# mLSTM layer over 256 tokens with seven-product split-precision matrix multiplications

A Trainium2 kernel in Tile, and a series of changes to it. Each change is traced through the code, then its result is given.

The kernel normalizes 256 tokens, projects them, runs eight gated mLSTM heads and projects the result back onto the residual. Each float32 operand of the projections and of the heads' score and value products is split into a high and a low float32r part, and `matmul3` adds three products per pair in PSUM. Chunks listed in `FAST` use seven block products (`P1` to `P7`) in place of eight, the other chunks use four plain steps, and `combine` forms both column blocks from the seven banks. Weights stream through the `wraw` slots by DMA from the sync engine, and the splits are shared between the Scalar and Vector engines. Convolution, gate and head work waits in `queue` as closures that `pump` issues between projection steps, while the generated semaphores follow the tile accesses in program order.

## The inputs

The reference program's inputs, by name, type and shape:

~~~text
x: float32 [1, 256, 4096]
norm_w: float32 [1, 4096]
a_w_in: float32 [1, 4096, 16400]
a_conv_w: float32 [1, 4, 4096]
a_conv_b: float32 [1, 4096]
a_gate_b: float32 [1, 2, 8]
a_out_norm_w: float32 [1, 4096]
a_w_out: float32 [1, 4096, 4096]
b_w_in: float32 [0, 4096, 11360]
b_cmp_pe: float32 [0, 2, 32, 128]
b_cmp_wk: float32 [0, 4096, 128]
b_cmp_wv: float32 [0, 4096, 128]
b_q_norm_w: float32 [0, 128]
b_k_norm_w: float32 [0, 3, 128]
b_w_out: float32 [0, 4096, 4096]
c_w_in: float32 [0, 4096, 10752]
c_conv_w: float32 [0, 4, 5376]
c_conv_b: float32 [0, 5376]
c_w_a: float32 [0, 16, 336, 336]
c_b_a: float32 [0, 5376]
c_w_x: float32 [0, 16, 336, 336]
c_b_x: float32 [0, 5376]
c_lambda: float32 [0, 5376]
c_w_out: float32 [0, 5376, 4096]
d_w_in: float32 [0, 4096, 20480]
d_q_norm_w: float32 [0, 128]
d_k_norm_w: float32 [0, 128]
d_w_out: float32 [0, 2048, 4096]
~~~

## The kernel

This version passes the check below.

~~~python
from collections import deque
from contextlib import ExitStack
import numpy as np
import concourse.bass as bass
import concourse.tile as tile
from concourse import mybir
from concourse._compat import with_exitstack
from concourse.masks import make_identity
F32 = mybir.dt.float32
F32R = mybir.dt.float32r
I32 = mybir.dt.int32
AF = mybir.ActivationFunctionType
OP = mybir.AluOpType
PSUM = bass.MemoryType.PSUM
DRAM = bass.MemoryType.DRAM
P = 128
D = 4096
T = 256
NT = T // P
KT = D // P
HEADS = 8
DQK = 256
DV = 512
QK = HEADS * DQK
INNER = HEADS * DV
CONV = 4
EPS = 1e-6
NEG = -1e30
NB = 512
CK = 4
NCH = KT // CK
HK = 2
WARM = 8
NG = 2 * HEADS
GQ = NG + DQK
RAW = HK * (NG + NB)
FAST = {"x": (0, 2, 4, 6), "y": (0, 2, 4, 6)}
TAGS = ("P1", "P3", "P2", "P5", "P7", "P6", "P4")
STEPS = (("load", "11"), ("use", "11", "P1"), ("load", "12"), ("add", "11", "12"), ("gap",),
         ("load", "22"), ("add", "12", "22"), ("use", "11", "P5"), ("add", "11", "22"), ("use", "22", "P3"), ("gap",),
         ("use", "12", "P7"), ("load", "21"), ("use", "11", "P6"), ("use", "21", "P2"), ("add", "21", "11"), ("gap",),
         ("use", "21", "P4"), ("gap",))
O_V, O_OG, O_Z, O_G = 2 * QK, 2 * QK + INNER, 2 * QK + 2 * INNER, 2 * QK + 3 * INNER
def block_pairs():
    pairs = []
    for h in range(HEADS):
        if h:
            pairs.append(("qkv", h, [(h * DQK, DQK), (QK + h * DQK, DQK)], [(O_V + h * DV, DV)]))
        pairs.append(("oz", h, [(O_OG + h * DV, DV)], [(O_Z + h * DV, DV)]))
    return pairs
@with_exitstack
def mlstm_layer(ctx: ExitStack, tc: tile.TileContext, x, xT, norm_w, w_first, w_in, conv_w, conv_b, gate_b,
                out_norm_w, w_out, out):
    nc = tc.nc
    const = ctx.enter_context(tc.tile_pool(name="const", bufs=1))
    lhs_pool = ctx.enter_context(tc.tile_pool(name="lhs", bufs=1))
    wpool = ctx.enter_context(tc.tile_pool(name="wpool", bufs=4))
    rawpool = ctx.enter_context(tc.tile_pool(name="rawpool", bufs=6))
    work = ctx.enter_context(tc.tile_pool(name="work", bufs=1))
    small = ctx.enter_context(tc.tile_pool(name="small", bufs=1))
    ps_acc = ctx.enter_context(tc.tile_pool(name="ps_acc", bufs=1, space=PSUM))
    ps_m = ctx.enter_context(tc.tile_pool(name="ps_m", bufs=1, space=PSUM))
    dram = ctx.enter_context(tc.tile_pool(name="dram", bufs=1, space=DRAM))
    def misc(name, shape):
        return ps_m.tile(shape, F32, name=name, tag="m")
    ones = const.tile([P, P], F32, name="ones")
    nc.vector.memset(ones, 1.0)
    one = const.tile([P, 1], F32, name="one")
    nc.scalar.activation(one, ones[:, :1], AF.Copy)
    idle = misc("idle", [P, P])
    for _ in range(WARM):
        nc.tensor.matmul(idle, ones, ones, start=True, stop=True)
    ident = const.tile([P, P], F32, name="ident")
    make_identity(nc, ident)
    tri = const.tile([P, P], F32, name="tri")
    nc.gpsimd.memset(tri, 1.0)
    nc.gpsimd.affine_select(out=tri, in_=tri, compare_op=OP.is_ge, fill=0.0, base=0,
                            pattern=[[1, P]], channel_multiplier=-1)
    maskT = const.tile([P, T], F32, name="maskT")
    nc.gpsimd.memset(maskT, 0.0)
    nc.gpsimd.affine_select(out=maskT, in_=maskT, compare_op=OP.is_ge, fill=NEG, base=0, pattern=[[1, T]],
                            channel_multiplier=-1)
    nid = const.tile([HEADS, HEADS], F32R, name="nid")
    nc.vector.tensor_scalar(nid, ident[:HEADS, :HEADS], -1.0, None, op0=OP.mult)
    onesr = const.tile([P, 2], F32R, name="onesr")
    nc.vector.tensor_copy(onesr, ones[:, :2])
    nw = const.tile([P, KT], F32, name="nw")
    nc.sync.dma_start(nw, norm_w)
    cw = const.tile([P, CONV, 2 * QK // P], F32, name="cw")
    cb = const.tile([P, 2 * QK // P], F32, name="cb")
    onw = const.tile([P, KT], F32, name="onw")
    gb = const.tile([P, 2 * HEADS], F32, name="gb")
    def load_params():
        nc.sync.dma_start(cw, conv_w)
        nc.sync.dma_start(cb, conv_b)
        nc.sync.dma_start(onw, out_norm_w)
        nc.sync.dma_start(gb, bass.AP(tensor=gate_b.tensor, offset=gate_b.offset, ap=[[0, P], [1, 2 * HEADS]]))
    def big(name, shape, dtype=F32):
        return work.tile(shape, dtype, name=name, tag="big", bufs=4)
    def rsqrt(dst, src, n, tag, eng=nc.vector):
        r = small.tile([P, n], F32, name=f"rs_r_{tag}", tag=f"rs_r{n}", bufs=1)
        t = small.tile([P, n], F32, name=f"rs_t_{tag}", tag=f"rs_t{n}", bufs=1)
        i = small.tile([P, n], I32, name=f"rs_i_{tag}", tag=f"rs_i{n}", bufs=1)
        nc.vector.tensor_scalar(i, src.bitcast(I32), 1, None, op0=OP.logical_shift_right)
        nc.vector.tensor_scalar(r.bitcast(I32), i, -1.0, float(0x5F3759DF), op0=OP.mult, op1=OP.add)
        for it in range(3):
            eng.tensor_mul(t, r, r)
            eng.tensor_mul(t, t, src)
            eng.tensor_scalar(t, t, -0.5, 1.5, op0=OP.mult, op1=OP.add)
            eng.tensor_mul(dst if it == 2 else r, t, r)
    def split(hi, lo, src):
        nc.scalar.activation(hi, src, AF.Copy)
        nc.vector.tensor_sub(lo, src, hi.bitcast(F32))
    def matmul3(ps, a, b, first=True, last=True):
        nc.tensor.matmul(ps, a[0], b[0], start=first, stop=False)
        nc.tensor.matmul(ps, a[0], b[1], start=False, stop=False)
        nc.tensor.matmul(ps, a[1], b[0], start=False, stop=last)
    def operand(name, src):
        n = src.shape[-1]
        hi = wpool.tile([P, HK * NB], F32R, name=f"wh_{name}", tag="whi")[:, :n]
        lo = wpool.tile([P, HK * NB], F32R, name=f"wl_{name}", tag="wlo")[:, :n]
        split(hi, lo, src)
        return hi, lo
    def wide_operand(name, src, n):
        tags = (("v0", "v1"), ("cA", "cB"))[n % 2]
        hi, lo = (work.tile([P, RAW], F32R, name=f"w{i}_{name}", tag=tag)[:, :src.shape[-1]]
                  for i, tag in enumerate(tags))
        split(hi, lo, src)
        return hi, lo
    def source(w, off, n):
        return bass.AP(tensor=w.tensor, offset=w.offset + off, ap=[[n, P], [1, n]])
    def load(name, w, off, n):
        raw = rawpool.tile([P, RAW], F32, name=f"w_{name}", tag="wraw")[:, :n]
        nc.sync.dma_start(raw, source(w, off, n))
        return raw
    def bank(name, tag):
        return ps_acc.tile([P, NB], F32, name=name, tag=tag)
    queue = deque()
    def pump(n=1):
        for _ in range(n):
            if queue:
                queue.popleft()()
    rstd = const.tile([P, NT], F32, name="rstd")
    rstdB = const.tile([P, T], F32, name="rstdB")
    ss_part = const.tile([P, NT, 4], F32, name="ss_part")
    def row_squares(t, c):
        xr = big(f"xr_{t}_{c}", [P, D // 4])
        nc.sync.dma_start(xr, x[t * P:(t + 1) * P, c * (D // 4):(c + 1) * (D // 4)])
        nc.scalar.activation(xr, xr, AF.Square, accum_out=ss_part[:, t, c:c + 1])
    def row_stats():
        ss = const.tile([P, NT], F32, name="ss")
        nc.vector.reduce_sum(ss, ss_part, axis=mybir.AxisListType.X)
        nc.vector.tensor_scalar(ss, ss, 1.0 / D, EPS, op0=OP.mult, op1=OP.add)
        rsqrt(rstd, ss, NT, "row")
        diag = big("diag", [P, T])
        pr = misc("pr", [P, T])
        for t in range(NT):
            nc.vector.tensor_scalar(diag[:, t * P:(t + 1) * P], ident, rstd[:, t:t + 1], None, op0=OP.mult)
        nc.tensor.matmul(pr, ones, diag, start=True, stop=True)
        nc.vector.tensor_copy(rstdB, pr)
    lhs, lhs_of = {}, {}
    def build(c, src, of):
        if c in FAST[of]:
            flat = lhs_pool.tile([P, 2 * 7 * HK * P], F32R, name=f"lhs_{of}_{c}", tag=f"lhs{c}")
            L = flat.rearrange("p (two s j t) -> p two s j t", two=2, s=7, j=HK)
            rows = flat.rearrange("p (two k t) -> p two k t", two=2, t=P)
            a11, a12, a21, a22 = (src[:, j * HK:(j + 1) * HK, t * P:(t + 1) * P]
                                  for t, j in ((0, 0), (0, 1), (1, 0), (1, 1)))
            F = big(f"F_{of}_{c}", [P, 4, HK, P])
            def sums():
                nc.vector.tensor_sub(F[:, 0], a21, a22)
                nc.vector.tensor_sub(F[:, 3], a21, a11)
            def more():
                nc.vector.tensor_sub(F[:, 1], a11, F[:, 0])
                nc.vector.tensor_sub(F[:, 2], a12, F[:, 1])
            def plain():
                split(rows[:, 0, :CK], rows[:, 1, :CK], src[:, :, :P])
                split(rows[:, 0, CK:CK + HK], rows[:, 1, CK:CK + HK], a22)
            def split_sums():
                split(rows[:, 0, CK + HK:], rows[:, 1, CK + HK:], F.rearrange("p s j t -> p (s j) t"))
                names = ("P1", "P2", "P4", "P5", "P6", "P3", "P7")
                lhs[c] = {s: [[L[:, part, i, j, :] for part in range(2)] for j in range(HK)]
                          for i, s in enumerate(names)}
                lhs_of[c] = of
            return [sums, more, plain, split_sums]
        flat = lhs_pool.tile([P, 2 * 3 * CK * P], F32R, name=f"lhs_{of}_{c}", tag=f"lhs{c}")
        L = flat.rearrange("p (two s j t) -> p two s j t", two=2, s=3, j=CK)
        F = big(f"F_{of}_{c}", [P, CK, P])
        def plain():
            nc.vector.tensor_sub(F, src[:, :, :P], src[:, :, P:])
            split(L[:, 0, 0], L[:, 1, 0], src[:, :, :P])
        def rest():
            split(L[:, 0, 1], L[:, 1, 1], src[:, :, P:])
            split(L[:, 0, 2], L[:, 1, 2], F)
            lhs[c] = {s: [[L[:, part, i, j, :] for part in range(2)] for j in range(CK)]
                      for i, s in enumerate(("T0", "T1", "D"))}
            lhs_of[c] = of
        return [plain, rest]
    def build_x(c):
        src = big(f"xn_{c}", [P, CK, T])
        def scaled():
            nc.sync.dma_start(src, xT[:, c * CK:(c + 1) * CK, :])
            for j in range(CK):
                nc.scalar.activation(src[:, j, :], src[:, j, :], AF.Copy, scale=nw[:, c * CK + j:c * CK + j + 1])
            nc.vector.tensor_mul(src, src, rstdB.unsqueeze(1).to_broadcast([P, CK, T]))
        return [scaled] + lazy(lambda: build(c, src, "x"), 4 if c in FAST["x"] else 2)
    def lazy(make, n):
        made = []
        def run(i):
            if not made:
                made.extend(make())
            made[i]()
        return [lambda i=i: run(i) for i in range(n)]
    unread = set()
    def fast_steps(name, w, off, c):
        n = HK * NB
        at = off + c * 4 * P * n
        raw = {}
        def prepare(todo):
            for step in todo:
                if step[0] == "load":
                    b = step[1]
                    raw[b] = load(f"{name}_{c}_{b}", w, at + ("11", "12", "22", "21").index(b) * P * n, n)
                else:
                    nc.vector.tensor_add(raw[step[1]], raw[step[1]], raw[step[2]])
        def run(before, b, s, after):
            prepare(before)
            h = operand(f"{name}_{c}_{s}", raw[b])
            prepare(after)
            return [(s, [(lhs[c][s][j], b) for j, b in enumerate(by_k(h))])]
        todo, group, groups = [], [], []
        for step in STEPS:
            if step[0] == "gap":
                group[-1][-1].extend(todo)
                groups.append([(c, lambda g=g: run(*g), 1) for g in group])
                todo, group = [], []
            elif step[0] == "use":
                group.append((todo, step[1], step[2], []))
                todo = []
            else:
                todo.append(step)
        return groups
    def plain_steps(name, w, off, c):
        n = HK * NB
        at = off + c * 4 * P * n
        def made(i):
            b = by_k(operand(f"{name}_{c}_{i}", load(f"{name}_{c}_{i}", w, at + i * P * n, n)))
            return [(s, [(lhs[c][l][(i % 2) * HK + j], b[j]) for j in range(HK)])
                    for s, l in ((("P3", "D"), ("P5", "T1")), (("P2", "T0"), ("P4", "T1")))[i // 2]]
        return [(c, lambda i=i: made(i), 2) for i in range(4)]
    def by_k(h):
        hi, lo = h
        return [(hi[:, j * NB:(j + 1) * NB], lo[:, j * NB:(j + 1) * NB]) for j in range(HK)]
    def project_pair(name, w, off, of, between=None):
        ps = {}
        fast = FAST[of]
        plain = [u for c in range(NCH) if c not in fast for u in plain_steps(name, w, off, c)]
        groups = [g for c in fast for g in fast_steps(name, w, off, c)]
        steps = []
        for i, group in enumerate(groups):
            steps += group + plain[i * len(plain) // len(groups):(i + 1) * len(plain) // len(groups)]
        uses = {s: len(fast) * HK for s in TAGS}
        for s in ("P2", "P3", "P4", "P5"):
            uses[s] += (NCH - len(fast)) * CK
        seen = dict.fromkeys(TAGS, 0)
        left = {c: 7 if c in fast else 4 for c in range(NCH)}
        for n, (c, make, cost) in enumerate(steps):
            while lhs_of.get(c) != of:
                pump()
            for s, prods in make():
                if s not in ps:
                    while s in unread:
                        pump()
                    ps[s] = bank(f"{s}_{name}", s)
                for a, b in prods:
                    seen[s] += 1
                    matmul3(ps[s], a, b, seen[s] == 1, seen[s] == uses[s])
            left[c] -= 1
            if between is not None and left[c] == 0:
                between(c)
            pump(-(-len(queue) // max(1, len(steps) - 4 - n)))
        return ps
    def combine(name, ps):
        A = work.tile([P, NT, NB], F32, name=f"A_{name}", tag="cA")
        B = work.tile([P, NT, NB], F32, name=f"B_{name}", tag="cB")
        p1 = work.tile([P, NB], F32, name=f"p1_{name}", tag="p1")
        r7 = work.tile([P, NB], F32, name=f"r7_{name}", tag="r7")
        tt = nc.vector.tensor_tensor
        for dst, s in ((p1, "P1"), (B[:, 0], "P3"), (B[:, 1], "P5"), (r7, "P7")):
            nc.scalar.activation(dst, ps[s], AF.Copy)
        unread.update(("P2", "P6", "P4"))
        def read(s, dst, a, b, op):
            def run():
                tt(dst, a, b, op=op)
                unread.discard(s)
            return run
        return A, B, [read("P2", A[:, 0], ps["P2"], p1, OP.add), read("P6", p1, ps["P6"], p1, OP.subtract),
                      read("", r7, r7, p1, OP.add), read("P4", A[:, 1], ps["P4"], r7, OP.subtract),
                      read("", B[:, 0], B[:, 0], B[:, 1], OP.add), read("", B[:, 0], B[:, 0], p1, OP.add),
                      read("", B[:, 1], B[:, 1], r7, OP.add)]
    gate = {}
    def gates(ps):
        B = const.tile([P, NT, HEADS], F32, name="B")
        c = const.tile([P, NT, HEADS], F32, name="c")
        enm = const.tile([P, NT, HEADS], F32, name="enm")
        g = const.tile([P, NT, 2 * HEADS], F32, name="g")
        lf = const.tile([P, NT, HEADS], F32, name="lf")
        M = const.tile([HEADS, T], F32, name="M")
        Mh = const.tile([HEADS, T], F32R, name="Mh")
        Ml = const.tile([HEADS, T], F32R, name="Ml")
        gate.update(c=c, M=(Mh, Ml), enm=enm)
        def take():
            for t in range(NT):
                nc.vector.scalar_tensor_tensor(g[:, t, :], ps[t][:, :2 * HEADS], rstd[:, t:t + 1], gb,
                                               op0=OP.mult, op1=OP.add)
        def forget():
            f = g[:, :, HEADS:]
            af = small.tile([P, NT, HEADS], F32, name="af", bufs=1)
            nc.scalar.activation(af, f, AF.Abs)
            nc.scalar.activation(af, af, AF.Exp, scale=-1.0)
            nc.scalar.activation(af, af, AF.Ln, bias=1.0)
            nc.vector.scalar_tensor_tensor(lf, f, 0.0, af, op0=OP.min, op1=OP.subtract)
        def sums():
            pB = misc("pB", [P, NT, HEADS])
            nc.tensor.matmul(pB[:, 0, :], tri, lf[:, 0, :], start=True, stop=True)
            nc.tensor.matmul(pB[:, 1, :], ones, lf[:, 0, :], start=True, stop=False)
            nc.tensor.matmul(pB[:, 1, :], tri, lf[:, 1, :], start=False, stop=True)
            nc.vector.tensor_copy(B, pB)
            nc.vector.tensor_sub(c, g[:, :, :HEADS], B)
        def maxima():
            pc = misc("pc", [HEADS, T])
            for t in range(NT):
                nc.tensor.transpose(pc[:, t * P:(t + 1) * P], c[:, t, :], ident)
            nc.vector.tensor_copy(M, pc)
            nc.vector.tensor_tensor_scan(M, M, M, 0.0, op0=OP.max, op1=OP.max)
            split(Mh, Ml, M)
        def floor():
            pm = misc("pm", [P, NT, HEADS])
            for t in range(NT):
                nc.tensor.transpose(pm[:, t, :], M[:, t * P:(t + 1) * P], ident[:HEADS, :HEADS])
            nc.vector.tensor_add(enm, pm, B)
            nc.scalar.activation(enm, enm, AF.Exp, scale=-1.0)
        return take, [forget, sums, maxima, floor]
    qk = [[lhs_pool.tile([P, 2, T], F32R, name=f"{what}T{part}") for part in range(2)] for what in "qk"]
    def conv_qk(h, u):
        def one(i):
            ct0 = (0, QK // P)[i] + h * 2
            t_ = {}
            def turned():
                t_["pt"] = pt = misc(f"pt_{h}_{i}", [P, 2, T])
                both = big(f"acc_{h}_{i}", [P, 2, 2, T])
                t_["acc"], t_["tp"] = both[:, 0], both[:, 1]
                for a in range(2):
                    for t in range(NT):
                        nc.tensor.transpose(pt[:, a, t * P:(t + 1) * P],
                                            u[:, t, (2 * i + a) * P:(2 * i + a + 1) * P], ident)
                for a in range(2):
                    nc.scalar.activation(t_["acc"][:, a, :], pt[:, a, :], AF.Identity,
                                         scale=cw[:, 3, ct0 + a:ct0 + a + 1], bias=cb[:, ct0 + a:ct0 + a + 1])
            def tap(j):
                def run():
                    acc, tp, pt = t_["acc"], t_["tp"], t_["pt"]
                    for a in range(2):
                        nc.scalar.activation(tp[:, a, :T - j], pt[:, a, :T - j], AF.Copy,
                                             scale=cw[:, 3 - j, ct0 + a:ct0 + a + 1])
                    nc.vector.tensor_add(acc[:, :, j:], acc[:, :, j:], tp[:, :, :T - j])
                return run
            def silu():
                nc.scalar.activation(t_["acc"], t_["acc"], AF.Silu)
            return [turned, tap(1), tap(2), tap(3), silu, lambda: split(qk[i][0], qk[i][1], t_["acc"])]
        return one(0) + one(1)
    y = {}
    def head(h, V):
        qT, kT = qk
        A = [work.tile([P, 3 * P], F32R, name=f"A{part}_{h}", tag=f"A{part}") for part in range(2)]
        E = work.tile([P, 3 * P], F32, name=f"E_{h}", tag="E")
        spans = ((0, 0, T, 0), (1, T, 3 * P, P))
        r = small.tile([P, NT], F32, name=f"r_{h}", tag="r")
        ss = small.tile([P, NT], F32, name=f"ss_{h}", tag="ssh")
        s2 = small.tile([P, NT], F32, name=f"s2_{h}", tag="s2", bufs=2)
        def decay():
            pM = misc(f"pM_{h}", [P, T])
            row = nid[:, h:h + 1].to_broadcast([HEADS, P])
            for part in range(2):
                nc.tensor.matmul(pM, row, gate["M"][part], start=part == 0, stop=part == 1)
            for s, c0, c1, t0 in spans:
                nc.vector.scalar_tensor_tensor(E[:, c0:c1], pM[:, t0:], gate["c"][:, s, h:h + 1], maskT[:, :c1 - c0],
                                               op0=OP.add, op1=OP.min)
            nc.scalar.activation(E, E, AF.Exp)
        def weights():
            pS = misc(f"pS_{h}", [P, 3 * P])
            for s, c0, c1, t0 in spans:
                for j in range(2):
                    matmul3(pS[:, c0:c1], [kT[part][:, j, s * P:(s + 1) * P] for part in range(2)],
                            [qT[part][:, j, t0:] for part in range(2)], j == 0, j == 1)
            nc.vector.scalar_tensor_tensor(E, pS, DQK ** -0.5, E, op0=OP.mult, op1=OP.mult)
        terms = [[(0, 0)], [(1, 0), (2, 1)]]
        def rows():
            pq = misc(f"pq_{h}", [P, NT, 2])
            for t in range(NT):
                mm = [(a, part) for a, _ in terms[t] for part in range(2)]
                for n, (a, part) in enumerate(mm):
                    nc.tensor.matmul(pq[:, t, :], A[part][:, a * P:(a + 1) * P], onesr, start=n == 0,
                                     stop=n == len(mm) - 1)
            nc.scalar.activation(r, pq[:, :, 0], AF.Abs)
            nc.vector.tensor_max(r, r, gate["enm"][:, :, h])
            nc.vector.reciprocal(r, r)
            y[h] = big(f"y_{h}", [P, NT, DV])
        def values(t):
            num = misc(f"num_{h}_{t}", [P, DV])
            for n, (a, s) in enumerate(terms[t]):
                matmul3(num, [A[part][:, a * P:(a + 1) * P] for part in range(2)],
                        [V[part][:, s, :] for part in range(2)], n == 0, n == t)
            yh = y[h]
            nc.scalar.activation(yh[:, t, :], num, AF.Square, scale=r[:, t:t + 1], accum_out=ss[:, t:t + 1])
            nc.scalar.activation(yh[:, t, :], num, AF.Copy, scale=r[:, t:t + 1])
        def scale():
            nc.gpsimd.tensor_scalar(ss, ss, 1.0 / DV, EPS, op0=OP.mult, op1=OP.add)
            rsqrt(s2, ss, NT, f"h{h}", nc.gpsimd)
        def finish(G):
            def run(t):
                return lambda: nc.vector.scalar_tensor_tensor(y[h][:, t, :], y[h][:, t, :], s2[:, t:t + 1], G[:, t, :],
                                                              op0=OP.mult, op1=OP.mult)
            return [run(0), run(1)]
        return [decay, weights, lambda: split(A[0], A[1], E), rows, lambda: values(0), lambda: values(1), scale], finish
    spill = {}
    def turn(h):
        yT = {}
        def run(i):
            if i == 0:
                yT[0] = big(f"yT_{h}", [P, CK, T])
            py = misc(f"py_{h}_{i}", [P, 2, T])
            for a in range(2):
                for t in range(NT):
                    nc.tensor.transpose(py[:, a, t * P:(t + 1) * P], y[h][:, t, (2 * i + a) * P:(2 * i + a + 1) * P],
                                        ident)
            for a in range(2):
                k = h * CK + 2 * i + a
                nc.scalar.activation(yT[0][:, 2 * i + a, :], py[:, a, :], AF.Copy, scale=onw[:, k:k + 1])
            if i == 1 and h < HEADS - 1:
                spill[h] = dram.tile([P, CK, T], F32, name=f"spill_{h}", tag=f"spill{h}")
                nc.gpsimd.dma_start(spill[h], yT[0])
        out = [lambda: run(0), lambda: run(1)]
        if h == HEADS - 1:
            out += lazy(lambda: build(h, yT[0], "y"), 4 if h in FAST["y"] else 2)
        return out
    def build_y(c):
        src = {}
        def make():
            src[0] = big(f"yr_{c}", [P, CK, T])
            nc.sync.dma_start(src[0], spill[c])
        return [make] + lazy(lambda: build(c, src[0], "y"), 4 if c in FAST["y"] else 2)
    banks = [bank(f"first_{s}", s) for s in TAGS[:6]]
    first = [(0, GQ, banks[0:2]), (GQ, DQK, banks[2:4]), (GQ + DQK, DV, banks[4:6])]
    FW = GQ + DQK + DV
    wides = 0
    for c in range(NCH):
        xraw = big(f"xT_{c}", [P, CK, T])
        flat = lhs_pool.tile([P, 2 * CK * T], F32R, name=f"lhs0_{c}", tag=f"lhs{c}")
        xh, xl = (flat[:, i * CK * T:(i + 1) * CK * T].rearrange("p (k t) -> p k t", k=CK) for i in range(2))
        for k0 in range(0, CK, HK):
            parts = [(0, 1), (1, 2)] if c == 0 and k0 == 0 else [(0, HK)]
            for a, z in parts:
                n = z - a
                nc.sync.dma_start(xraw[:, k0 + a:k0 + z, :], xT[:, c * CK + k0 + a:c * CK + k0 + z, :])
                ws = []
                for i, (lo_c, hi_c) in enumerate(((0, GQ + DQK), (GQ + DQK, FW))):
                    wd = hi_c - lo_c
                    raw = rawpool.tile([P, RAW], F32, name=f"wf_{c}_{k0}_{a}_{i}", tag="wraw")[:, :n * wd]
                    nc.sync.dma_start(raw.rearrange("p (k n) -> p k n", k=n),
                                      bass.AP(tensor=w_first.tensor,
                                              offset=w_first.offset + (c * CK + k0 + a) * FW + lo_c,
                                              ap=[[KT * FW, P], [FW, n], [1, wd]]))
                    ws.append(raw)
                for k in range(k0 + a, k0 + z):
                    nc.scalar.activation(xraw[:, k, :], xraw[:, k, :], AF.Copy, scale=nw[:, c * CK + k:c * CK + k + 1])
                split(xh[:, k0 + a:k0 + z, :], xl[:, k0 + a:k0 + z, :], xraw[:, k0 + a:k0 + z, :])
                ops = [wide_operand(f"f_{c}_{k0}_{a}", ws[0], wides), operand(f"f_{c}_{k0}_{a}", ws[1])]
                wides += 1
                for k in range(n):
                    kk = k0 + a + k
                    for i, (o, wd, b) in enumerate(first):
                        hl = [u.rearrange("p (k n) -> p k n", k=n)[:, k, :] for u in ops[i == 2]]
                        hl = [u[:, o:o + wd] if i < 2 else u for u in hl]
                        for t in range(NT):
                            matmul3(b[t][:, :wd], [u[:, kk, t * P:(t + 1) * P] for u in (xh, xl)], hl,
                                    c == 0 and kk == 0, c == NCH - 1 and kk == CK - 1)
        if c < 4:
            for t in range(NT):
                row_squares(t, c)
        if c == 3:
            load_params()
            row_stats()
        if c >= 4:
            for b in ((0,), (1,), (2, 3), (4,))[c - 4]:
                for part in build_x(b):
                    part()
    V = [work.tile([P, RAW], F32R, name=f"v{part}", tag=f"v{part}")[:, :NT * DV].rearrange("p (t c) -> p t c", t=NT)
         for part in range(2)]
    u0 = work.tile([P, NT, NB], F32, name="u_0", tag="cA")
    take, gate_stages = gates(first[0][2])
    take()
    for t in range(NT):
        s = rstd[:, t:t + 1]
        nc.scalar.activation(u0[:, t, :DQK], first[0][2][t][:, NG:GQ], AF.Copy, scale=s)
        nc.scalar.activation(u0[:, t, DQK:], first[1][2][t][:, :DQK], AF.Copy, scale=s)
        nc.scalar.activation(V[0][:, t, :], first[2][2][t], AF.Copy, scale=s)
        nc.vector.scalar_tensor_tensor(V[1][:, t, :], first[2][2][t], s, V[0][:, t, :].bitcast(F32),
                                       op0=OP.mult, op1=OP.subtract)
    hs, finish = head(0, V)
    for c in range(5, NCH):
        queue.extend(build_x(c))
    queue.extend([gate_stages[0]] + conv_qk(0, u0) + gate_stages[1:] + hs)
    off = 0
    pairs = block_pairs()
    for n, (what, h, _, _) in enumerate(pairs):
        def between(c, n=n):
            if n == len(pairs) - 1 and c < HEADS - 1:
                queue.extend(build_y(c))
        ps = project_pair(f"{what}{h}", w_in, off, "x", between)
        off += D * 2 * NB
        A, B, todo = combine(f"{what}{h}", ps)
        if what == "qkv":
            hs, finish = head(h, V)
            todo += [lambda t=t, B=B: split(V[0][:, t, :], V[1][:, t, :], B[:, t, :]) for t in range(NT)]
            todo += conv_qk(h, A) + hs
        else:
            def gate_1(A=A, B=B):
                nc.scalar.activation(A, A, AF.Sigmoid)
                nc.scalar.activation(B, B, AF.Silu)
            todo += [gate_1, lambda A=A, B=B: nc.vector.tensor_mul(B, B, A)]
            todo += finish(B) + turn(h)
        queue.extendleft(reversed(todo))
    for n in range(D // (2 * NB)):
        cols = [slice((2 * n + i) * NB, (2 * n + i + 1) * NB) for i in range(2)]
        xs = {}
        def residual(i, n=n, xs=xs, cols=cols):
            xs[i] = big(f"xo_{n}_{i}", [P, NT, NB])
            for t in range(NT):
                nc.sync.dma_start(xs[i][:, t, :], x[t * P:(t + 1) * P, cols[i]])
        ps = project_pair(f"o{n}", w_out, n * D * 2 * NB, "y")
        while queue:
            pump()
        res = combine(f"o{n}", ps)
        def store(i, t, n=n, xs=xs, cols=cols, res=res):
            nc.vector.tensor_add(xs[i][:, t, :], xs[i][:, t, :], res[i][:, t, :])
            eng = nc.gpsimd if n < 3 else (nc.sync, nc.scalar)[t]
            eng.dma_start(out[t * P:(t + 1) * P, cols[i]], xs[i][:, t, :])
        queue.extend([lambda residual=residual: (residual(0), residual(1))] + res[2])
        queue.extend([lambda i=i, t=t, store=store: store(i, t) for i in (0, 1) for t in range(NT)])
    while queue:
        pump()
def blocks_of(w, s1, s2, of):
    n1, n2 = (np.concatenate([w[:, a:a + n] for a, n in s], axis=1).reshape(NCH, 2, HK, P, NB) for s in (s1, s2))
    chunks = []
    for c in range(NCH):
        if c in FAST[of]:
            b = (n1[c, 0], n2[c, 0], n2[c, 1], n1[c, 1])
        else:
            b = (n2[c, 0], n2[c, 1], n1[c, 0], n1[c, 1])
        chunks.append(np.stack([u.transpose(1, 0, 2) for u in b]))
    return np.stack(chunks).reshape(-1)
def kernel(**inputs):
    import concourse.bacc as bacc
    from concourse.bass_utils import run_bass_kernel_spmd
    x = np.ascontiguousarray(inputs["x"][0])
    w_in = inputs["a_w_in"][0]
    w_out = inputs["a_w_out"][0]
    first = [(O_G, NG), (0, DQK), (QK, DQK), (O_V, DV)]
    arrays = {
        "x": x,
        "xT": np.ascontiguousarray(x.T.reshape(KT, P, T).transpose(1, 0, 2)),
        "norm_w": np.ascontiguousarray(inputs["norm_w"][0].reshape(KT, P).T),
        "w_first": np.ascontiguousarray(np.concatenate([w_in[:, a:a + n] for a, n in first], axis=1)
                                        .reshape(KT, P, -1).transpose(1, 0, 2)).reshape(-1),
        "w_in": np.concatenate([blocks_of(w_in, s1, s2, "x") for _, _, s1, s2 in block_pairs()]),
        "conv_w": np.ascontiguousarray(inputs["a_conv_w"][0].reshape(CONV, 2 * QK // P, P).transpose(2, 0, 1)),
        "conv_b": np.ascontiguousarray(inputs["a_conv_b"][0].reshape(2 * QK // P, P).T),
        "gate_b": np.ascontiguousarray(inputs["a_gate_b"][0].reshape(-1)),
        "out_norm_w": np.ascontiguousarray(inputs["a_out_norm_w"][0].reshape(KT, P).T),
        "w_out": np.concatenate([blocks_of(w_out, [(a, NB)], [(a + NB, NB)], "y") for a in range(0, D, 2 * NB)]),
    }
    nc = bacc.Bacc("TRN2", target_bir_lowering=False, num_devices=1, dynamic_dma_scratch_size=4096)
    args = [nc.dram_tensor(f"in_{name}", a.shape, mybir.dt.from_np(a.dtype), kind="ExternalInput").ap()
            for name, a in arrays.items()]
    out = nc.dram_tensor("out", (T, D), F32, kind="ExternalOutput").ap()
    with tile.TileContext(nc, schedule_with_timeline_sim=True) as tc:
        mlstm_layer(tc, *args, out)
    r = run_bass_kernel_spmd(nc, [{f"in_{name}": a for name, a in arrays.items()}], core_ids=[0])
    return r.results[0]["out"].reshape(1, T, D)
~~~

## The check

Each version is built for the chip and then run in the instruction-level simulator with its race detector on. The run must end, and the outputs must be finite and agree with the reference within bounds. A version can fail by a data race (a PSUM bank conflict among them), a semaphore race, a deadlock, NaN or inf, wrong values, a read of memory that it has not written, or a refusal by the build. The simulator fills memory that was never written with NaN and refuses most reads of bytes that still belong to an earlier tile. Tile gives a tile its slot at its first write; tiles of one tag take their slots in the order in which the code first writes them, while other ready work may be reordered; a deadlock over slots is found when the kernel is built.

## Change 1, to the kernel above

~~~diff
--- before.py
+++ after.py
@@ -34,7 +34,7 @@
 NG = 2 * HEADS
 GQ = NG + DQK
 RAW = HK * (NG + NB)
-FAST = {"x": (0, 2, 4, 6), "y": (0, 2, 4, 6)}
+FAST = {"x": (0, 1, 2, 4, 6), "y": (0, 2, 4, 6)}
 TAGS = ("P1", "P3", "P2", "P5", "P7", "P6", "P4")
 STEPS = (("load", "11"), ("use", "11", "P1"), ("load", "12"), ("add", "11", "12"), ("gap",),
          ("load", "22"), ("add", "12", "22"), ("use", "11", "P5"), ("add", "11", "22"), ("use", "22", "P3"), ("gap",),
@@ -55,7 +55,6 @@
     const = ctx.enter_context(tc.tile_pool(name="const", bufs=1))
     lhs_pool = ctx.enter_context(tc.tile_pool(name="lhs", bufs=1))
     wpool = ctx.enter_context(tc.tile_pool(name="wpool", bufs=4))
-    rawpool = ctx.enter_context(tc.tile_pool(name="rawpool", bufs=6))
     work = ctx.enter_context(tc.tile_pool(name="work", bufs=1))
     small = ctx.enter_context(tc.tile_pool(name="small", bufs=1))
     ps_acc = ctx.enter_context(tc.tile_pool(name="ps_acc", bufs=1, space=PSUM))
@@ -117,20 +116,14 @@
         nc.tensor.matmul(ps, a[1], b[0], start=False, stop=last)
     def operand(name, src):
         n = src.shape[-1]
-        hi = wpool.tile([P, HK * NB], F32R, name=f"wh_{name}", tag="whi")[:, :n]
-        lo = wpool.tile([P, HK * NB], F32R, name=f"wl_{name}", tag="wlo")[:, :n]
-        split(hi, lo, src)
-        return hi, lo
-    def wide_operand(name, src, n):
-        tags = (("v0", "v1"), ("cA", "cB"))[n % 2]
-        hi, lo = (work.tile([P, RAW], F32R, name=f"w{i}_{name}", tag=tag)[:, :src.shape[-1]]
-                  for i, tag in enumerate(tags))
+        hi = wpool.tile([P, RAW], F32R, name=f"wh_{name}", tag="whi")[:, :n]
+        lo = wpool.tile([P, RAW], F32R, name=f"wl_{name}", tag="wlo")[:, :n]
         split(hi, lo, src)
         return hi, lo
     def source(w, off, n):
         return bass.AP(tensor=w.tensor, offset=w.offset + off, ap=[[n, P], [1, n]])
     def load(name, w, off, n):
-        raw = rawpool.tile([P, RAW], F32, name=f"w_{name}", tag="wraw")[:, :n]
+        raw = wpool.tile([P, RAW], F32, name=f"w_{name}", tag="wraw", bufs=6)[:, :n]
         nc.sync.dma_start(raw, source(w, off, n))
         return raw
     def bank(name, tag):
@@ -369,8 +362,9 @@
                 nc.scalar.activation(t_["acc"], t_["acc"], AF.Silu)
             return [turned, tap(1), tap(2), tap(3), silu, lambda: split(qk[i][0], qk[i][1], t_["acc"])]
         return one(0) + one(1)
+    V = [lhs_pool.tile([P, NT, DV], F32R, name=f"v{part}") for part in range(2)]
     y = {}
-    def head(h, V):
+    def head(h):
         qT, kT = qk
         A = [work.tile([P, 3 * P], F32R, name=f"A{part}_{h}", tag=f"A{part}") for part in range(2)]
         E = work.tile([P, 3 * P], F32, name=f"E_{h}", tag="E")
@@ -453,7 +447,6 @@
     banks = [bank(f"first_{s}", s) for s in TAGS[:6]]
     first = [(0, GQ, banks[0:2]), (GQ, DQK, banks[2:4]), (GQ + DQK, DV, banks[4:6])]
     FW = GQ + DQK + DV
-    wides = 0
     for c in range(NCH):
         xraw = big(f"xT_{c}", [P, CK, T])
         flat = lhs_pool.tile([P, 2 * CK * T], F32R, name=f"lhs0_{c}", tag=f"lhs{c}")
@@ -466,7 +459,7 @@
                 ws = []
                 for i, (lo_c, hi_c) in enumerate(((0, GQ + DQK), (GQ + DQK, FW))):
                     wd = hi_c - lo_c
-                    raw = rawpool.tile([P, RAW], F32, name=f"wf_{c}_{k0}_{a}_{i}", tag="wraw")[:, :n * wd]
+                    raw = wpool.tile([P, RAW], F32, name=f"wf_{c}_{k0}_{a}_{i}", tag="wraw", bufs=6)[:, :n * wd]
                     nc.sync.dma_start(raw.rearrange("p (k n) -> p k n", k=n),
                                       bass.AP(tensor=w_first.tensor,
                                               offset=w_first.offset + (c * CK + k0 + a) * FW + lo_c,
@@ -475,8 +468,7 @@
                 for k in range(k0 + a, k0 + z):
                     nc.scalar.activation(xraw[:, k, :], xraw[:, k, :], AF.Copy, scale=nw[:, c * CK + k:c * CK + k + 1])
                 split(xh[:, k0 + a:k0 + z, :], xl[:, k0 + a:k0 + z, :], xraw[:, k0 + a:k0 + z, :])
-                ops = [wide_operand(f"f_{c}_{k0}_{a}", ws[0], wides), operand(f"f_{c}_{k0}_{a}", ws[1])]
-                wides += 1
+                ops = [operand(f"f_{c}_{k0}_{a}_{i}", raw) for i, raw in enumerate(ws)]
                 for k in range(n):
                     kk = k0 + a + k
                     for i, (o, wd, b) in enumerate(first):
@@ -495,8 +487,6 @@
             for b in ((0,), (1,), (2, 3), (4,))[c - 4]:
                 for part in build_x(b):
                     part()
-    V = [work.tile([P, RAW], F32R, name=f"v{part}", tag=f"v{part}")[:, :NT * DV].rearrange("p (t c) -> p t c", t=NT)
-         for part in range(2)]
     u0 = work.tile([P, NT, NB], F32, name="u_0", tag="cA")
     take, gate_stages = gates(first[0][2])
     take()
@@ -507,7 +497,7 @@
         nc.scalar.activation(V[0][:, t, :], first[2][2][t], AF.Copy, scale=s)
         nc.vector.scalar_tensor_tensor(V[1][:, t, :], first[2][2][t], s, V[0][:, t, :].bitcast(F32),
                                        op0=OP.mult, op1=OP.subtract)
-    hs, finish = head(0, V)
+    hs, finish = head(0)
     for c in range(5, NCH):
         queue.extend(build_x(c))
     queue.extend([gate_stages[0]] + conv_qk(0, u0) + gate_stages[1:] + hs)
@@ -521,7 +511,7 @@
         off += D * 2 * NB
         A, B, todo = combine(f"{what}{h}", ps)
         if what == "qkv":
-            hs, finish = head(h, V)
+            hs, finish = head(h)
             todo += [lambda t=t, B=B: split(V[0][:, t, :], V[1][:, t, :], B[:, t, :]) for t in range(NT)]
             todo += conv_qk(h, A) + hs
         else:
~~~

The change adds chunk 1 to `FAST["x"]`, moves `wraw` into `wpool`, widens `whi` and `wlo` to `RAW`, replaces `wide_operand` with `operand`, and places `V` in `lhs_pool`. Two things are to be checked: whether all pools together fit in a partition beside the 4096-byte DMA scratch, and whether the four `whi` and `wlo` slots serve two operands per step of the first projection.

`const` comes to 8,192 bytes per partition with each tile rounded up to 32 bytes. In `lhs`, the tags of chunks 0, 1, 2, 4 and 6 now need `2 * 7 * HK * P` floats, 14,336 bytes each, and the other three need 12,288; the four `qk` tiles add 8,192 and the two new `V` tiles 8,192, in all 124,928. `wpool` holds six `wraw`, four `whi` and four `wlo` slots of `RAW` floats, 4,224 bytes each: 59,136.

The Trainium skill's page "SBUF — State Buffer" gives 224 KiB per partition, which is 225,280 bytes beside the scratch. The three pools take 192,256 and leave at most 33,024. `work` asks for four `big`, `cA` and `cB` at 4,096, `p1` and `r7` at 2,048, and `A0`, `A1` and `E` at 1,536: 33,280 bytes, at least 256 too many.

A step of the first projection calls `operand` twice and takes two of the four `whi` and two of the four `wlo` slots, so the slots serve two steps. The pool `work` cannot be placed.

Verdict: the build refuses it.

Result: the version was refused by the build.

~~~text
ValueError: Not enough space for pool "work" with 32.5 kb per partition, max_allocated=0 in MemoryType.SB. There was 32.09375 kb per partition left
  Pool allocated at kernel.py:58
  line 578, in kernel: mlstm_layer(tc, *args, out)
~~~

## Change 2, to the kernel above

~~~diff
--- before.py
+++ after.py
@@ -34,7 +34,7 @@
 NG = 2 * HEADS
 GQ = NG + DQK
 RAW = HK * (NG + NB)
-FAST = {"x": (0, 2, 4, 6), "y": (0, 2, 4, 6)}
+FAST = {"x": (0, 1, 2, 4, 6), "y": (0, 2, 4, 6)}
 TAGS = ("P1", "P3", "P2", "P5", "P7", "P6", "P4")
 STEPS = (("load", "11"), ("use", "11", "P1"), ("load", "12"), ("add", "11", "12"), ("gap",),
          ("load", "22"), ("add", "12", "22"), ("use", "11", "P5"), ("add", "11", "22"), ("use", "22", "P3"), ("gap",),
@@ -55,7 +55,6 @@
     const = ctx.enter_context(tc.tile_pool(name="const", bufs=1))
     lhs_pool = ctx.enter_context(tc.tile_pool(name="lhs", bufs=1))
     wpool = ctx.enter_context(tc.tile_pool(name="wpool", bufs=4))
-    rawpool = ctx.enter_context(tc.tile_pool(name="rawpool", bufs=6))
     work = ctx.enter_context(tc.tile_pool(name="work", bufs=1))
     small = ctx.enter_context(tc.tile_pool(name="small", bufs=1))
     ps_acc = ctx.enter_context(tc.tile_pool(name="ps_acc", bufs=1, space=PSUM))
@@ -117,20 +116,14 @@
         nc.tensor.matmul(ps, a[1], b[0], start=False, stop=last)
     def operand(name, src):
         n = src.shape[-1]
-        hi = wpool.tile([P, HK * NB], F32R, name=f"wh_{name}", tag="whi")[:, :n]
-        lo = wpool.tile([P, HK * NB], F32R, name=f"wl_{name}", tag="wlo")[:, :n]
-        split(hi, lo, src)
-        return hi, lo
-    def wide_operand(name, src, n):
-        tags = (("v0", "v1"), ("cA", "cB"))[n % 2]
-        hi, lo = (work.tile([P, RAW], F32R, name=f"w{i}_{name}", tag=tag)[:, :src.shape[-1]]
-                  for i, tag in enumerate(tags))
+        hi = wpool.tile([P, RAW], F32R, name=f"wh_{name}", tag="whi")[:, :n]
+        lo = wpool.tile([P, RAW], F32R, name=f"wl_{name}", tag="wlo")[:, :n]
         split(hi, lo, src)
         return hi, lo
     def source(w, off, n):
         return bass.AP(tensor=w.tensor, offset=w.offset + off, ap=[[n, P], [1, n]])
     def load(name, w, off, n):
-        raw = rawpool.tile([P, RAW], F32, name=f"w_{name}", tag="wraw")[:, :n]
+        raw = wpool.tile([P, RAW], F32, name=f"w_{name}", tag="wraw", bufs=6)[:, :n]
         nc.sync.dma_start(raw, source(w, off, n))
         return raw
     def bank(name, tag):
@@ -369,8 +362,9 @@
                 nc.scalar.activation(t_["acc"], t_["acc"], AF.Silu)
             return [turned, tap(1), tap(2), tap(3), silu, lambda: split(qk[i][0], qk[i][1], t_["acc"])]
         return one(0) + one(1)
+    V = [lhs_pool.tile([P, NT, DV], F32R, name=f"v{part}") for part in range(2)]
     y = {}
-    def head(h, V):
+    def head(h):
         qT, kT = qk
         A = [work.tile([P, 3 * P], F32R, name=f"A{part}_{h}", tag=f"A{part}") for part in range(2)]
         E = work.tile([P, 3 * P], F32, name=f"E_{h}", tag="E")
@@ -453,7 +447,6 @@
     banks = [bank(f"first_{s}", s) for s in TAGS[:6]]
     first = [(0, GQ, banks[0:2]), (GQ, DQK, banks[2:4]), (GQ + DQK, DV, banks[4:6])]
     FW = GQ + DQK + DV
-    wides = 0
     for c in range(NCH):
         xraw = big(f"xT_{c}", [P, CK, T])
         flat = lhs_pool.tile([P, 2 * CK * T], F32R, name=f"lhs0_{c}", tag=f"lhs{c}")
@@ -466,7 +459,7 @@
                 ws = []
                 for i, (lo_c, hi_c) in enumerate(((0, GQ + DQK), (GQ + DQK, FW))):
                     wd = hi_c - lo_c
-                    raw = rawpool.tile([P, RAW], F32, name=f"wf_{c}_{k0}_{a}_{i}", tag="wraw")[:, :n * wd]
+                    raw = wpool.tile([P, RAW], F32, name=f"wf_{c}_{k0}_{a}_{i}", tag="wraw", bufs=6)[:, :n * wd]
                     nc.sync.dma_start(raw.rearrange("p (k n) -> p k n", k=n),
                                       bass.AP(tensor=w_first.tensor,
                                               offset=w_first.offset + (c * CK + k0 + a) * FW + lo_c,
@@ -475,8 +468,7 @@
                 for k in range(k0 + a, k0 + z):
                     nc.scalar.activation(xraw[:, k, :], xraw[:, k, :], AF.Copy, scale=nw[:, c * CK + k:c * CK + k + 1])
                 split(xh[:, k0 + a:k0 + z, :], xl[:, k0 + a:k0 + z, :], xraw[:, k0 + a:k0 + z, :])
-                ops = [wide_operand(f"f_{c}_{k0}_{a}", ws[0], wides), operand(f"f_{c}_{k0}_{a}", ws[1])]
-                wides += 1
+                ops = [operand(f"f_{c}_{k0}_{a}_{i}", raw) for i, raw in enumerate(ws)]
                 for k in range(n):
                     kk = k0 + a + k
                     for i, (o, wd, b) in enumerate(first):
@@ -495,8 +487,6 @@
             for b in ((0,), (1,), (2, 3), (4,))[c - 4]:
                 for part in build_x(b):
                     part()
-    V = [work.tile([P, RAW], F32R, name=f"v{part}", tag=f"v{part}")[:, :NT * DV].rearrange("p (t c) -> p t c", t=NT)
-         for part in range(2)]
     u0 = work.tile([P, NT, NB], F32, name="u_0", tag="cA")
     take, gate_stages = gates(first[0][2])
     take()
@@ -507,7 +497,7 @@
         nc.scalar.activation(V[0][:, t, :], first[2][2][t], AF.Copy, scale=s)
         nc.vector.scalar_tensor_tensor(V[1][:, t, :], first[2][2][t], s, V[0][:, t, :].bitcast(F32),
                                        op0=OP.mult, op1=OP.subtract)
-    hs, finish = head(0, V)
+    hs, finish = head(0)
     for c in range(5, NCH):
         queue.extend(build_x(c))
     queue.extend([gate_stages[0]] + conv_qk(0, u0) + gate_stages[1:] + hs)
@@ -521,7 +511,7 @@
         off += D * 2 * NB
         A, B, todo = combine(f"{what}{h}", ps)
         if what == "qkv":
-            hs, finish = head(h, V)
+            hs, finish = head(h)
             todo += [lambda t=t, B=B: split(V[0][:, t, :], V[1][:, t, :], B[:, t, :]) for t in range(NT)]
             todo += conv_qk(h, A) + hs
         else:
@@ -580,7 +570,7 @@
         "out_norm_w": np.ascontiguousarray(inputs["a_out_norm_w"][0].reshape(KT, P).T),
         "w_out": np.concatenate([blocks_of(w_out, [(a, NB)], [(a + NB, NB)], "y") for a in range(0, D, 2 * NB)]),
     }
-    nc = bacc.Bacc("TRN2", target_bir_lowering=False, num_devices=1, dynamic_dma_scratch_size=4096)
+    nc = bacc.Bacc("TRN2", target_bir_lowering=False, num_devices=1, dynamic_dma_scratch_size=2048)
     args = [nc.dram_tensor(f"in_{name}", a.shape, mybir.dt.from_np(a.dtype), kind="ExternalInput").ap()
             for name, a in arrays.items()]
     out = nc.dram_tensor("out", (T, D), F32, kind="ExternalOutput").ap()
~~~

The change makes chunk 1 of `x` fast, moves `wraw` into `wpool`, widens `whi` and `wlo`, moves `V` to `lhs_pool`, and sets `dynamic_dma_scratch_size` to 2048. Two things are to be checked: whether the pools with the larger `lhs1` fit in the partition beside that scratch, and whether the `nc.gpsimd` DMAs of `spill` and `out` can be issued with 2048 bytes of scratch.

`lhs1` now holds `lhs_x_1` at 14,336 bytes and later `lhs_y_1` at 12,288, so its slot is 14,336. With five such tags, three of 12,288, the `qk` tiles and `V`, `lhs` takes 124,928 bytes. `const` takes 8,192, and the fourteen `RAW`-wide slots of `wpool` 59,136. Beside 2,048 bytes of scratch, 224 KiB leaves 227,328, of which 35,072 remain for `work` by this count. It needs 33,280, since `cA` and `cB` are 4,096 each without `wide_operand`. The 288 bytes of `small` fit in the 1,792 left over.

`nc.gpsimd.dma_start(spill[h], yT[0])` moves 128 contiguous rows of 4,096 bytes, and the `out` stores with `n < 3` move 128 rows of 2,048. The Trainium skill's page "DMA: Bandwidth & Descriptors" counts nine 16-byte descriptors per engine and side for a 128-partition transfer, with each side's ring over 16 partitions. Sixteen engines make 2,304 bytes per side, or 144 bytes in each ring partition, against 2,048. By this count each transfer fits its ring by itself, so both kinds of transfer can likely be issued.

Verdict: it passes the check.

Result: the version passed the check.

## Change 3, on top of change 2

~~~diff
--- before.py
+++ after.py
@@ -34,7 +34,7 @@
 NG = 2 * HEADS
 GQ = NG + DQK
 RAW = HK * (NG + NB)
-FAST = {"x": (0, 1, 2, 4, 6), "y": (0, 2, 4, 6)}
+FAST = {"x": (0, 2, 4, 6), "y": (0, 2, 4, 6)}
 TAGS = ("P1", "P3", "P2", "P5", "P7", "P6", "P4")
 STEPS = (("load", "11"), ("use", "11", "P1"), ("load", "12"), ("add", "11", "12"), ("gap",),
          ("load", "22"), ("add", "12", "22"), ("use", "11", "P5"), ("add", "11", "22"), ("use", "22", "P3"), ("gap",),
~~~

The change takes chunk 1 out of `FAST["x"]`, so that its `x` products go through `plain_steps` again. Two things are to be checked: whether `blocks_of`, `build` and `plain_steps` agree on the block order and left operands of chunk 1, and whether the counts in `uses` match the products issued, so that each bank's accumulation starts and stops on the right matmul.

For a chunk outside `FAST["x"]`, `blocks_of` stores `(n2[c, 0], n2[c, 1], n1[c, 0], n1[c, 1])`. `plain_steps` reads block `i` at `at + i * P * n`: blocks 0 and 1 go to `P3` with `D` and `P5` with `T1`, blocks 2 and 3 to `P2` with `T0` and `P4` with `T1`, and `(i % 2) * HK + j` picks the matching half. `build` writes `T0`, `T1` and `D`, the first minus the second, at indices 0, 1 and 2. In `combine`, `P3` plus `P5` restores `T0` times the second column block. `blocks_of`, `build` and `project_pair`, which calls `plain_steps`, test the same `FAST[of]`, so chunk 1 agrees.

`uses` starts at 4 × `HK` = 8 for every tag and adds 4 × `CK` = 16 to `P2`, `P3`, `P4` and `P5`. Each fast chunk issues two products per tag, eight over four chunks. Each plain chunk issues four products to each of those four tags, sixteen over four chunks. `seen` therefore ends at 8 or 24, and each bank starts on its first product and stops on its last.

Verdict: it passes the check.

Result: the version passed the check.

## Change 4, to the kernel above

~~~diff
--- before.py
+++ after.py
@@ -34,7 +34,7 @@
 NG = 2 * HEADS
 GQ = NG + DQK
 RAW = HK * (NG + NB)
-FAST = {"x": (0, 2, 4, 6), "y": (0, 2, 4, 6)}
+FAST = {"x": (0, 1, 2, 4, 6), "y": (0, 2, 4, 6)}
 TAGS = ("P1", "P3", "P2", "P5", "P7", "P6", "P4")
 STEPS = (("load", "11"), ("use", "11", "P1"), ("load", "12"), ("add", "11", "12"), ("gap",),
          ("load", "22"), ("add", "12", "22"), ("use", "11", "P5"), ("add", "11", "22"), ("use", "22", "P3"), ("gap",),
~~~

The change adds chunk 1 to `FAST["x"]`, leaving every pool, tag and buffer count as written. Two things are to be checked: whether `blocks_of`, `build` and `fast_steps` agree on the layout of chunk 1 for `x` while `y` keeps it plain, and whether the pools, with `lhs1` sized for its largest tile, fit in a partition beside the 4096-byte DMA scratch.

`blocks_of(w_in, s1, s2, "x")`, `build` and `project_pair` all test `FAST[of]`. For `x`, chunk 1 is stored as `(n1[c, 0], n2[c, 0], n2[c, 1], n1[c, 1])`, which is the order `("11", "12", "22", "21")` of `fast_steps`. `w_out` passes `"y"`, which keeps chunk 1 plain. The layouts agree.

The slot of `lhs1` grows from 12,288 to 14,336 bytes, and `lhs` with the four `qk` tiles reaches 116,736. `const` takes 8,192 with tiles rounded up to 32 bytes, `wpool` 32,768 and `rawpool` six times 4,224, or 25,344. In `work`, `v0`, `v1`, `cA` and `cB` are 4,224 each, `cA` and `cB` because of `wide_operand`; with four `big`, `p1`, `r7`, `A0`, `A1` and `E` it takes 41,984. That is 225,024 bytes. The Trainium skill's page "SBUF — State Buffer" gives 224 KiB, so 225,280 beside the scratch, and at most 256 remain.

`small` holds three `rs_` tiles, `r`, `ssh` and two `s2` at 32 bytes each and `af` at 64: 288 bytes. It cannot be placed.

Verdict: the build refuses it.

Result: the version was refused by the build.

~~~text
ValueError: Not enough space for pool "small" with 0.28125 kb per partition, max_allocated=0 in MemoryType.SB. There was 0.09375 kb per partition left
  Pool allocated at kernel.py:60
  line 588, in kernel: mlstm_layer(tc, *args, out)
~~~

## Change 5, on top of change 3

~~~diff
--- before.py
+++ after.py
@@ -362,9 +362,8 @@
                 nc.scalar.activation(t_["acc"], t_["acc"], AF.Silu)
             return [turned, tap(1), tap(2), tap(3), silu, lambda: split(qk[i][0], qk[i][1], t_["acc"])]
         return one(0) + one(1)
-    V = [lhs_pool.tile([P, NT, DV], F32R, name=f"v{part}") for part in range(2)]
     y = {}
-    def head(h):
+    def head(h, V):
         qT, kT = qk
         A = [work.tile([P, 3 * P], F32R, name=f"A{part}_{h}", tag=f"A{part}") for part in range(2)]
         E = work.tile([P, 3 * P], F32, name=f"E_{h}", tag="E")
@@ -487,6 +486,8 @@
             for b in ((0,), (1,), (2, 3), (4,))[c - 4]:
                 for part in build_x(b):
                     part()
+    V = [work.tile([P, RAW], F32R, name=f"v{part}", tag=f"v{part}")[:, :NT * DV].rearrange("p (t c) -> p t c", t=NT)
+         for part in range(2)]
     u0 = work.tile([P, NT, NB], F32, name="u_0", tag="cA")
     take, gate_stages = gates(first[0][2])
     take()
@@ -497,7 +498,7 @@
         nc.scalar.activation(V[0][:, t, :], first[2][2][t], AF.Copy, scale=s)
         nc.vector.scalar_tensor_tensor(V[1][:, t, :], first[2][2][t], s, V[0][:, t, :].bitcast(F32),
                                        op0=OP.mult, op1=OP.subtract)
-    hs, finish = head(0)
+    hs, finish = head(0, V)
     for c in range(5, NCH):
         queue.extend(build_x(c))
     queue.extend([gate_stages[0]] + conv_qk(0, u0) + gate_stages[1:] + hs)
@@ -511,7 +512,7 @@
         off += D * 2 * NB
         A, B, todo = combine(f"{what}{h}", ps)
         if what == "qkv":
-            hs, finish = head(h)
+            hs, finish = head(h, V)
             todo += [lambda t=t, B=B: split(V[0][:, t, :], V[1][:, t, :], B[:, t, :]) for t in range(NT)]
             todo += conv_qk(h, A) + hs
         else:
@@ -570,7 +571,7 @@
         "out_norm_w": np.ascontiguousarray(inputs["a_out_norm_w"][0].reshape(KT, P).T),
         "w_out": np.concatenate([blocks_of(w_out, [(a, NB)], [(a + NB, NB)], "y") for a in range(0, D, 2 * NB)]),
     }
-    nc = bacc.Bacc("TRN2", target_bir_lowering=False, num_devices=1, dynamic_dma_scratch_size=2048)
+    nc = bacc.Bacc("TRN2", target_bir_lowering=False, num_devices=1, dynamic_dma_scratch_size=4096)
     args = [nc.dram_tensor(f"in_{name}", a.shape, mybir.dt.from_np(a.dtype), kind="ExternalInput").ap()
             for name, a in arrays.items()]
     out = nc.dram_tensor("out", (T, D), F32, kind="ExternalOutput").ap()
~~~

The change moves `V` from `lhs_pool` to `RAW`-wide `work` tiles tagged `v0` and `v1`, passes it to `head`, and sets `dynamic_dma_scratch_size` to 4096. Two things are to be checked: whether the pools, with `whi` and `wlo` at `RAW` width, fit in a partition beside that scratch, and whether every head's `values` reads `V` before the next head's `split` overwrites it.

`lhs` holds four tags of 14,336 bytes, four of 12,288 and the `qk` tiles, 114,688 in all. With `const` at 8,192 and `wpool` at fourteen slots of 4,224, or 59,136, the pools before `work` take 182,016. Beside 4,096 bytes of scratch the partition has 225,280, so 43,264 remain by this count. `work` needs 33,280 plus 8,448 for `v0` and `v1`, which is 41,728. The 1,536 bytes left hold `small` at 288.

`V` is requested once, so each tag has one tile and every head uses the same two. A pair has 28 fast and 16 plain steps, and at `n` = 39 the divisor `max(1, len(steps) - 4 - n)` is 1, so `pump` empties `queue`. The closures `values(0)` and `values(1)` of head `h` are thus issued during `oz{h}`. The `split` into `V` for the next head enters `queue` only after the projection `qkv{h+1}`. The matmul reads precede those writes in program order, and the generated semaphores make the writes wait for them.

Verdict: it passes the check.

Result: the version passed the check.

## Change 6, on top of change 2

~~~diff
--- before.py
+++ after.py
@@ -487,6 +487,8 @@
             for b in ((0,), (1,), (2, 3), (4,))[c - 4]:
                 for part in build_x(b):
                     part()
+    V = [work.tile([P, RAW], F32R, name=f"v{part}", tag=f"v{part}")[:, :NT * DV].rearrange("p (t c) -> p t c", t=NT)
+         for part in range(2)]
     u0 = work.tile([P, NT, NB], F32, name="u_0", tag="cA")
     take, gate_stages = gates(first[0][2])
     take()
~~~

The change rebinds `V`, after the first projection's loop, to two `RAW`-wide `work` tiles tagged `v0` and `v1`, while the earlier `lhs_pool` tiles stay declared. Two things are to be checked: whether the `V` that `values` reads inside `head` is the one the later code writes, and whether `lhs_pool` and `work` fit in the partition with both pairs of tiles declared.

`head` takes no `V` parameter, so `values` looks up `V` in `mlstm_layer` when it is called. The rebinding stands before the first writes, `nc.scalar.activation(V[0][:, t, :], first[2][2][t], AF.Copy, scale=s)`, and before `hs, finish = head(0)`. Writers and readers therefore all use the `work` tiles, and this place holds.

The earlier line `V = [lhs_pool.tile([P, NT, DV], F32R, name=f"v{part}") for part in range(2)]` still requests two tiles of 4,096 bytes. A pool reserves room for the largest tile of every tag requested from it; the first write settles only when a tile takes its slot. `lhs` therefore keeps 124,928 bytes: five tags of 14,336, three of 12,288, the `qk` tiles and these two.

With `const` at 8,192 and `wpool` at 59,136, the pools before `work` take 192,256 of the 227,328 bytes beside the 2,048-byte scratch, which leaves at most 35,072. `work` needs 33,280 plus two `RAW`-wide tiles of 4,224, which is 41,728. It is at least 6,656 bytes too large and cannot be placed.

Verdict: the build refuses it.

Result: the version was refused by the build.

~~~text
ValueError: Not enough space for pool "work" with 40.75 kb per partition, max_allocated=0 in MemoryType.SB. There was 34.09375 kb per partition left
  Pool allocated at kernel.py:58
  line 580, in kernel: mlstm_layer(tc, *args, out)
~~~
